# A change to a kernel

A Trainium2 kernel in raw Bass. Each change is traced through the code before it is run; then its result is given, and at the end why.

## The inputs

From the reference program:

~~~python
D_MODEL = 1024
BATCH = 1
SEQ = 512
DEPTH = 1
LRU_WIDTH = D_MODEL * 5 // 4
LRU_HEADS = 10
LRU_HEAD_DIM = LRU_WIDTH // LRU_HEADS
LRU_C = 8.0
LRU_CONV = 4
POOL_WIDTH = D_MODEL
POOL_WINDOWS = (2, 4, 8, 16)
POOL_GROUPS = len(POOL_WINDOWS)
POOL_GROUP_DIM = POOL_WIDTH // POOL_GROUPS
N_BRANCHES = 2
IN_WIDTH = LRU_WIDTH + POOL_WIDTH + N_BRANCHES * D_MODEL
D_FF = D_MODEL * 11 // 4
FFN_CONV = 3
RMS_EPS = 1e-6
SSM_WIDTH = 512
SSM_GROUP = 16
SSM_GROUPS = SSM_WIDTH // SSM_GROUP
SSM_STATE = 64
ATT_HEADS = 8
ATT_HEAD_DIM = 64
ATT_WIDTH = ATT_HEADS * ATT_HEAD_DIM
KV_LATENT = 128
IDX_HEADS = 4
IDX_HEAD_DIM = 64
TOPK_MAX = 256
Q_BLOCK = 128
FFN_HIDDEN = ((-(-8 * D_MODEL // 3) + 255) // 256) * 256
IN_SIZES = (SSM_WIDTH, ATT_WIDTH, KV_LATENT, IDX_HEADS * IDX_HEAD_DIM, IDX_HEAD_DIM, IDX_HEADS, D_MODEL, D_MODEL)
D_IN = sum(IN_SIZES)
EPS = 1e-6
_drawn_inputs = setup_inputs
def setup_inputs(seed=0):
    out = dict(first_inputs(seed))
    for name, value in second_inputs(seed + 1).items():
        if name != "x":
            out[name + "_2"] = value
    return out
def setup_inputs(seed=0):
    import zlib
    import numpy as np
    out = dict(_drawn_inputs(seed))
    spreads = {}
    factors = {'b_gate': 8.0,
     'ba_f': 8.0,
     'bx_f': 8.0,
     'ba_b': 8.0,
     'bx_b': 8.0,
     'b_pool': 8.0,
     'conv_f_b': 7.528,
     'b_mod_2': 5.779,
     'norm1_g_2': 8.0,
     'ssm_a_re_2': 64.0,
     'ssm_a_im_2': 64.0,
     'ssm_log_dt_2': 64.0,
     'ssm_b_re_2': 64.0,
     'ssm_b_im_2': 64.0,
     'ssm_c_re_2': 64.0,
     'ssm_c_im_2': 64.0,
     'b_ssm_glu_2': 46.898,
     'kv_norm_g_2': 8.0,
     'idx_k_norm_g_2': 8.0,
     'norm2_g_2': 3.892}
    for name, (base, spread) in spreads.items():
        noise = np.random.default_rng([zlib.crc32(name.encode()), seed]).standard_normal(out[name].shape)
        drawn = base * np.exp(spread * noise) if base else spread * noise
        out[name] = jnp.asarray(drawn.astype(out[name].dtype))
    for name, factor in factors.items():
        out[name] = (out[name] * factor).astype(out[name].dtype)
    return out
~~~

## The kernel

This version passes the check below. Parts that the changes do not touch are left out, as marked.

~~~python
from contextlib import ExitStack
import numpy as np
import concourse.bass as bass
from concourse import mybir
F32 = mybir.dt.float32
F32R = mybir.dt.float32r
ALU = mybir.AluOpType
ACT = mybir.ActivationFunctionType
S = 512
UB = 8
NRAW = 3
NHL = 3
LOOK = 2
NBLK = 1976
NUNIT = NBLK // UB
EPS = 1e-6
NEG = -3.0e38
BIG = 1.0e30
NBANK = 8
VECS = [
    ("g_mix", 8), ("b_gate", 16), ("conv_a_w", 40), ("conv_a_b", 10),
    ("ba_f", 10), ("bx_f", 10), ("ba_b", 10), ("bx_b", 10), ("lam_f", 10), ("lam_b", 10),
    ("b_pool", 8), ("pool_scale", 8), ("g_ffn", 8), ("conv_f_w", 132), ("conv_f_b", 44),
    ("g_final", 8), ("c_2", 8), ("b_mod_2", 48), ("norm1_g_2", 8), ("ssm_a_re_2", 16),
    ("ssm_a_im_2", 16), ("ssm_log_dt_2", 16), ("ssm_d_2", 4), ("b_ssm_glu_2", 16),
    ("kv_norm_g_2", 1), ("idx_k_norm_g_2", 1), ("norm2_g_2", 8), ("final_g_2", 8),
]
VOFF = {}
NV = 0
# ... lines 30 to 32 left out
SMALL = [("t0", 20), ("t1", 20), ("t2", 20), ("t3", 20), ("half8", 20), ("neg8", 20), ("mag", 16),
# ... lines 34 to 37 left out
SOFF = {}
# ... lines 39 to 43 left out
MIX = []
# ... lines 45 to 62 left out
FIRST_IN = [("w_in", 0), ("w_in", 10), ("w_in", 1), ("w_in", 11)]
FIRST_UP = [("w_up", 0), ("w_up", 22), ("w_up", 1), ("w_up", 23)]
FIRST_IN_2 = [("w_in_2", 0), ("w_in_2", 1), ("w_in_2", 2), ("w_in_2", 3)]
FIRST_FFN_2 = [("w_ffn_gate_2", 0), ("w_ffn_up_2", 0), ("w_ffn_gate_2", 1), ("w_ffn_up_2", 1)]
UP_STEPS = (0, 0, 1, 1, 0, 1) + (0, 1, 1, 0, 1) * 3 + (0,)
MOD_FROM = 3
ORDER = (
# ... lines 70 to 73 left out
ROOTS = [1, 2, 3, "ki", "ck", 5, 6]
class Book:
    def __init__(self):
        self.events, self.gone, self.home, self.before, self.real = {}, {}, {}, {}, False
    def note(self, name, event):
        if self.real:
            assert self.events[name] == event, name
        else:
            assert name not in self.events, name
            self.events[name] = event
    def free(self, name, event):
        if not self.real:
            self.gone.setdefault(name, []).append(event)
    def at(self, *name):
        return self.events[name] if self.real else self.events.get(name, (None, 0))
    def freed(self, *name):
        most = {}
        for b in self.before[name]:
            for sem, n in self.gone[b] if self.real else self.gone.get(b, ()):
                if n > most.get(id(sem), (sem, 0))[1]:
                    most[id(sem)] = (sem, n)
        return list(most.values())
class Sig:
    def __init__(self, book, sem, by=1):
        self.book, self.sem, self.by, self.n = book, sem, by, 0
    def tick(self, name=None, *freed):
        self.n += self.by
        if name:
            self.book.note(name, (self.sem, self.n))
        self.release(*freed)
        return self.sem, self.by
    def note(self, *name):
        self.book.note(name, (self.sem, self.n))
    def release(self, *freed):
        for f in freed:
            self.book.free(f, (self.sem, self.n))
    def now(self):
        return self.sem, self.n
class Eng:
    def __init__(self, eng):
        self.eng, self.seen = eng, {}
    def wait_ge(self, *events):
        for sem, value in events:
            if value > self.seen.get(id(sem), 0):
                self.seen[id(sem)] = value
                self.eng.wait_ge(sem, value)
class Counting:
    def done(self, *args, **kw):
        return self
    then_inc = wait_ge = matmul = transpose = activation = preload_act_table = dma_start = done
    tensor_tensor = tensor_scalar = scalar_tensor_tensor = tensor_tensor_scan = tensor_copy = done
    reciprocal = memset = max = match_replace = tensor_tensor_reduce = done
class Units:
    def __init__(self):
        self.blocks, self.next = 0, 0
    def due(self, n):
        out = []
        for b in range(self.blocks, self.blocks + n):
            if b % UB == 0:
                out += range(self.next, min(b // UB + LOOK + 1, NUNIT))
                self.next = max(self.next, min(b // UB + LOOK + 1, NUNIT))
        self.blocks += n
        return out
    def ahead(self):
        u = -(-self.blocks // UB)
        last = min(u + NHL, self.blocks // UB + NHL, NUNIT)
        out = list(range(self.next, last))
        self.next = max(self.next, last)
        return out
class Kit:
    def __init__(self, nc, top, x_d, w_d, mod_d, vec_d, cst_d, inv_d, ssm_d, uk_d, spill_d, tab_d,
                 out_d):
        self.nc = nc
        self.x_d, self.w_d, self.mod_d, self.vec_d, self.cst_d, self.inv_d = (
            x_d, w_d, mod_d, vec_d, cst_d, inv_d)
        self.ssm_d, self.uk_d, self.spill_d, self.tab_d, self.out_d = (
            ssm_d, uk_d, spill_d, tab_d, out_d)
        self.plan = []
        self.book = book = Book()
        self.at, self.freed = book.at, book.freed
        def sig(name, by=1):
            s = Sig(book, top.enter_context(nc.semaphore(name)), by)
            self.sigs.append(s)
            return s
        self.sigs = []
        self.pe_done, self.act_done = sig("pe_done"), sig("act_done")
        self.dve_done, self.pool_done = sig("dve_done"), sig("pool_done")
        self.w_hi, self.w_lo = sig("w_hi"), sig("w_lo")
        self.raw_in = [sig(f"raw_in{i}", 16) for i in range(NRAW)]
        self.mod_in = [sig(f"mod_in{i}", 16) for i in range(2)]
        self.x_in = [sig(f"x_in{i}", 16) for i in range(8)]
        self.vec_in, self.ident_in, self.tri_in, self.inv_in = (
            sig(n, 16) for n in ("vec_in", "ident_in", "tri_in", "inv_in"))
        self.ssm_in, self.uk_in, self.ki_in = (sig(n, 16) for n in ("ssm_in", "uk_in", "ki_in"))
        self.tab_out = sig("tab_out", 16)
        self.tab_in = [sig(f"tab_in{i}", 16) for i in range(3)]
        self.gate_io = [sig(f"gate_io{i}", 16) for i in range(16)]
        self.y_out = [sig(f"y_out{i}", 16) for i in range(2)]
        def sb(name, shape, dt=F32):
            return top.enter_context(nc.sbuf_tensor(name, shape, dt))
        self.banks = [top.enter_context(nc.psum_tensor(f"ps{i}", [128, S], F32))[:, :]
                      for i in range(NBANK)]
        self.raw = sb("raw", [128, NRAW, UB * 128])
        self.whi = sb("whi", [128, NHL, UB * 128], F32R)
        self.wlo = sb("wlo", [128, NHL, UB * 128], F32R)
        self.vec = sb("vec", [128, NV])
        self.cst = sb("cst", [128, 3, 128])
        self.sml = sb("sml", [128, 900])
        self.ident, self.ones, self.tri = (self.cst[:, i, :] for i in range(3))
        self.base = (nc.sbuf_base + 31) // 32 * 32
        self.slots = (nc.sbuf_usable_end - self.base) // (4 * S)
        self.made = {}
        self.bank = {}
    def vc(self, name, j=0, n=1):
        return self.vec[:, VOFF[name] + j:VOFF[name] + j + n]
    def sm(self, name, j=0, n=1):
        return self.sml[:, SOFF[name] + j:SOFF[name] + j + n]
    def place(self, i, n):
        if (i, n) not in self.made:
            self.made[i, n] = [self.nc.alloc_sbuf_tensor_at(
                f"pl_{k}{i}_{n}", [128, n * S], t, offset=self.base + 4 * S * i)[:, :]
                for k, t in (("f", F32), ("r", F32R))]
        return self.made[i, n]
    def sb(self, *name):
        return self.place(*self.book.home[name])[0]
    def sr(self, *name):
        return self.place(*self.book.home[name])[1]
    def ps(self, *name):
        return self.banks[self.bank[name]]
def layout(k):
    home, before = k.book.home, k.book.before
    free = [(i, None) for i in range(k.slots)]
    def put(name, i, n, old):
        assert name not in home, name
        home[name] = (i, n)
        before[name] = [o for o in dict.fromkeys(old) if o is not None]
    def take(*name):
        i, old = free.pop(0)
        put(name, i, 1, [old])
    def run(names, n):
        have = dict(free)
        i = next(i for i in sorted(have) if all(i + j in have for j in range(n)))
        free[:] = [f for f in free if not i <= f[0] < i + n]
        if len(names) == 1:
            put(names[0], i, n, [have[i + j] for j in range(n)])
        else:
            for j, name in enumerate(names):
                put(name, i + j, 1, [have[i + j]])
    def give(*name):
        i, n = home[name]
        free.extend((i + j, name) for j in range(n))
    def pair(*name):
        take(*name, "hi")
        take(*name, "lo")
    def give_pair(*name):
        give(*name, "hi")
        give(*name, "lo")
    def squares(n, m, keep=0):
        take("sq", n, m)
        if m != keep:
            give("sq", n, m)
    def rows(n):
        give("sq", n, 0)
        take("diag", n)
        give("diag", n)
    def normed(n, pairs):
        run([(pairs, m, h) for m in range(8) for h in ("hi", "lo")], 16)
        for m in range(8):
            take("nf", n, m)
            give("nf", n, m)
# ... lines 244 to 303 left out
    def constants():
        for _ in range(8):
            yield
        run([("trig",)], 2)
        take("tq", 0)
        take("tq", 1)
        yield
        run([("tabw",)], 2)
        for _ in range(16):
            yield
        for n in (("tabw",), ("tq", 0), ("tq", 1), ("trig",)):
            give(*n)
    consts = constants()
    for _ in range(8):
        next(consts)
    def glu_1(j):
        give("up", 22 + j)
        pair("act1", j)
        give("up", j)
    for j in range(22):
        take("up", j)
        if j:
            glu_1(j - 1)
        take("up", 22 + j)
        for _ in range(UP_STEPS[j]):
            next(consts, None)
    glu_1(21)
    for m in range(8):
        give_pair("h2", m)
    run([("ssm",)], 6)
    run([("uk",)], 2)
    for m in range(8):
        squares("g", m)
        squares(3, m)
# ... lines 338 to 359 left out
        def outputs(s):
            give("q1", s)
            give("q3", s)
            if s % 4 == 3:
                pair("ys", s // 4)
                give("xs", s // 4)
# ... lines 366 to 428 left out
        def scores(hh):
            for t in (3, 2, 1, 0):
                take("fs", hh, t)
                if t in (2, 0):
                    yield
# ... lines 434 to 452 left out
    def gates():
        for g in range(16):
            for _ in range(3):
                yield
            take("gate", g)
            give("gate", g)
            yield
    def glu():
        for m in range(8):
            take("sg", m)
            take("side", m)
            for _ in range(3):
                yield
            give("sg", m)
            yield
# ... lines 468 to 500 left out
def tensor_engine(k, T):
    at, sb, sr, done = k.at, k.sb, k.sr, k.pe_done
    matmul, transpose = T.eng.matmul, T.eng.transpose
    free = [(i, None) for i in range(NBANK - 1)]
    ready = set()
    k.plan.clear()
    def take(*tile):
        i, old = free.pop(0)
        k.bank[tile] = i
        k.book.before[tile] = [old] if old else []
        T.wait_ge(*k.freed(*tile))
        return k.banks[i]
    def give(*tile):
        free.append((k.bank[tile], tile))
    def block(tile, kk, pair, out, start, stop):
        u, j = divmod(len(k.plan), UB)
        k.plan.append((tile[0], kk, tile[1]))
        c = slice(128 * j, 128 * j + 128)
        wh, wl = k.whi[:, u % NHL, c], k.wlo[:, u % NHL, c]
        if j == 0:
            T.wait_ge(at("w_lo", u))
        T.wait_ge(at(pair, kk, "hi"))
        matmul(out, wh, sr(pair, kk, "hi"), start=start, stop=False)
        matmul(out, wl, sr(pair, kk, "hi"), start=False, stop=False)
        T.wait_ge(at(pair, kk, "lo"))
        mm = matmul(out, wh, sr(pair, kk, "lo"), start=False, stop=stop)
        if stop or j == UB - 1:
            mm.then_inc(*done.tick(tile if stop else None))
        if j == UB - 1:
            done.note("unit", u)
    def tile(w, m, ks, pair):
        if (w, m) in ready:
            return
        out = take(w, m)
        for kk in ks:
            block((w, m), kk, pair, out, kk == ks[0], kk == ks[-1])
        give(w, m)
    def first(tiles, pair):
        outs = []
        for kk in range(8):
            for n, t in enumerate(tiles):
                if kk == 0:
                    outs.append(take(*t))
                block(t, kk, pair, outs[n], kk == 0, kk == 7)
        for t in tiles:
            give(*t)
            ready.add(t)
    def squares_sum(norms, rows=128):
        b = take("sums", norms[0])
        for n in norms:
            T.wait_ge(at("sq_sum", n))
        T.wait_ge(at("ones"))
        for i, n in enumerate(norms):
            for t in range(4):
                c = 4 * i + t
                mm = matmul(b[:, c:c + 1], sb("sq", n, 0)[0:rows, 128 * t:128 * t + 128],
                            k.ones[0:rows, 0:1], start=True, stop=True)
        mm.then_inc(*done.tick(("sums", norms[0]), *[("sq", n, 0) for n in norms]))
        give("sums", norms[0])
    def to_rows(n):
        b = take("rows", n)
        T.wait_ge(at("diag", n))
        matmul(b, k.ones, sb("diag", n), start=True, stop=True).then_inc(
            *done.tick(("rows", n), ("diag", n)))
        give("rows", n)
# ... lines 566 to 598 left out
    def mod_sum(j):
        T.wait_ge(at("mod_acc", 8 * j + 7))
        for q in range(8):
            mm = matmul(k.banks[7][:, 8 * j + q:8 * j + q + 1],
                        sb("macc")[:, 128 * q:128 * q + 128], k.ones[:, 0:1],
                        start=True, stop=True)
        mm.then_inc(*done.tick(("mod_sum", j)))
    k.bank["mod_sum",] = 7
    steps = 0
    def mod_step():
        nonlocal steps
        if steps and steps % 8 == 0:
            mod_sum(steps // 8 - 1)
        steps += 1
# ... lines 613 to 623 left out
    def turn_b(c):
        b = take("s5_turn", c)
        T.wait_ge(at("s5_b"))
        for j in range(4):
            mm = transpose(b[:, 128 * j:128 * j + 128],
                           k.ssm[:, c, 4 * j:4 * j + 4, :].rearrange("p s n -> p (s n)"), k.ident)
        mm.then_inc(*done.tick(("s5_turn", c)))
        give("s5_turn", c)
# ... lines 632 to 731 left out
        def latent(hh):
            rows = slice(64 * (hh % 2), 64 * (hh % 2) + 64)
            b = take("ql_ps", hh)
            T.wait_ge(at("qt", hh // 2), at("uk"))
            matmul(b, k.uk[rows, 0, 128 * (hh // 2):128 * (hh // 2) + 128],
                   sb("qt", hh // 2)[rows], start=True, stop=True).then_inc(
                *done.tick(("ql_ps", hh), *([("qt", hh // 2)] if hh % 2 else [])))
            give("ql_ps", hh)
        def scores(hh):
            for t in (3, 2, 1, 0):
                b = take("sc", hh, t)
                T.wait_ge(at("ql", hh), at("ck"))
                matmul(b[:, 0:128 * (t + 1)], sb("ql", hh)[:, 128 * t:128 * t + 128],
                       sb("ck")[:, 0:128 * (t + 1)], start=True, stop=True).then_inc(
                    *done.tick(("sc", hh, t), *([("ql", hh)] if t == 0 else [])))
                if t in (2, 0):
                    give("sc", hh, t + 1)
                    give("sc", hh, t)
                    yield
# ... lines 751 to 786 left out
    def gates():
        for g in range(16):
            b = take("w_in_2", 12 + g)
            for i in range(8):
                block(("w_in_2", 12 + g), i, "u", b, i == 0, i == 7)
                if i in (1, 3, 5):
                    yield
            give("w_in_2", 12 + g)
            yield
    def glu():
        for m in range(8):
            bs = [take("w_ssm_glu_2", 8 + m), take("w_ssm_glu_2", m)]
            for b, o in zip(bs, (8 + m, m)):
                for i in range(4):
                    block(("w_ssm_glu_2", o), i, "ys", b, i == 0, i == 3)
                    if i == 1:
                        yield
                give("w_ssm_glu_2", o)
                yield
# ... lines 806 to 816 left out
    squares_sum([5])
    to_rows(5)
    first(FIRST_FFN_2, "h5")
    for j in range(22):
        tile("w_ffn_gate_2", j, range(8), "h5")
        tile("w_ffn_up_2", j, range(8), "h5")
    done.release(*[("h5", i, h) for i in range(8) for h in ("hi", "lo")])
    for m in range(8):
        tile("w_ffn_down_2", m, range(22), "act2")
    squares_sum([6])
    to_rows(6)
    assert len(k.plan) == NBLK
def scalar_engine(k, A):
    at, sb, sr, ps, freed, vc, sm, done = k.at, k.sb, k.sr, k.ps, k.freed, k.vc, k.sm, k.act_done
    act = A.eng.activation
    units = Units()
    def halves(due):
        for u in due:
            A.wait_ge(at("raw", u))
            if u >= NHL:
                A.wait_ge(at("unit", u - NHL))
            act(k.whi[:, u % NHL, :], k.raw[:, u % NRAW, :], ACT.Copy).then_inc(
                *k.w_hi.tick(("w_hi", u)))
    def weights(n):
        halves(units.due(n))
    def square(n, m, src, made, scale=1.0, last=False):
        if last:
            A.eng.preload_act_table(ACT.Sqrt)
        A.wait_ge(at(*made), *freed("sq", n, m))
        act(sb("sq", n, m), src, ACT.Square, scale=scale).then_inc(*done.tick(("sq", n, m)))
    def root(n, width):
        A.wait_ge(at("sums", n))
        act(sm("r", 4 * ROOTS.index(n), 4), ps("sums", n)[:, 0:4], ACT.Sqrt, bias=EPS,
            scale=1.0 / width).then_inc(*done.tick(("root", n), ("sums", n)))
    def rounded(pair, m, src, made):
        A.wait_ge(at(*made), *freed(pair, m, "hi"))
        act(sr(pair, m, "hi"), src, ACT.Copy).then_inc(*done.tick((pair, m, "hi")))
    def normed(n, pair, shift=None):
        halves(units.ahead())
        for m in range(8):
            A.wait_ge(at("nf", n, m), *freed(pair, m, "hi"))
            if shift:
                act(sr(pair, m, "hi"), sb("nf", n, m), ACT.Identity, bias=shift(m)).then_inc(
                    *done.tick((pair, m, "hi")))
            else:
                act(sr(pair, m, "hi"), sb("nf", n, m), ACT.Copy).then_inc(
                    *done.tick((pair, m, "hi")))
        weights(32)
    for m in range(4):
        A.eng.dma_start(sb("x0", m), k.x_d[m]).then_inc(*k.x_in[m].tick(("x0", m)))
    for m in range(8):
        square(1, m, sb("x0", m), ("x0", m), last=m == 7)
    A.wait_ge(at("vec"), at("ident"), at("tri"))
    root(1, 1024)
# ... lines 871 to 874 left out
    def gate_a(m):
        weights(8)
        A.wait_ge(at("w_in", 18 + m), *freed("ga", m))
        act(sb("ga", m), ps("w_in", 18 + m), ACT.Sigmoid, bias=vc("b_gate", m)).then_inc(
            *done.tick(("ga", m), ("w_in", 18 + m)))
    for kind, i in MIX:
        if kind == "ga":
            gate_a(i)
        elif kind == "pool":
# ... lines 884 to 886 left out
            A.wait_ge(at("w_in", 10 + i), at("pl_zero", i))
            act(sb("pl", i)[:, w // 2:w // 2 + S], ps("w_in", 10 + i), ACT.Copy).then_inc(
                *done.tick(("pl_in", i), ("w_in", 10 + i)))
        elif kind == "lru_in":
# ... lines 891 to 893 left out
            act(sb("xa", i), ps("w_in", i), ACT.Identity, bias=vc("conv_a_b", i),
                scale=vc("conv_a_w", 20 + i)).then_inc(*done.tick(("xa_tap", i)))
        elif kind == "lru":
            weights(4)
# ... lines 898 to 902 left out
            for d in range(2):
                A.wait_ge(at("rr", d, i), at("lam"), *freed("th", d, i))
                act(sb("th", d, i), sb("rr", d, i), ACT.Tanh,
                    scale=sm("half8", 10 * d + i)).then_inc(*done.tick(("th", d, i)))
            for d in range(2):
                A.wait_ge(at("th", d, i))
                act(sb("rr", d, i), sb("rr", d, i), ACT.Exp,
                    scale=sm("neg8", 10 * d + i)).then_inc(*done.tick(("decay", d, i)))
            for d in range(2):
                A.wait_ge(at("th", d, i))
# ... lines 913 to 922 left out
    def constants():
        act(sm("dt", 0, 16), vc("ssm_log_dt_2", 0, 16), ACT.Exp).then_inc(*done.tick(("s5_dt",)))
        yield
        yield
        A.wait_ge(at("s5_decay"))
        act(sm("mag", 0, 16), sm("ang", 0, 16), ACT.Exp).then_inc(*done.tick(("s5_mag",)))
        yield
        yield
        A.wait_ge(at("s5_angles"))
        act(sm("ps", 0, 16), sm("rr", 0, 16), ACT.Sin).then_inc(*done.tick(("s5_sin",)))
        act(sm("pc", 0, 16), sm("kk", 0, 16), ACT.Sin).then_inc(*done.tick(("s5_cos",)))
        yield
# ... lines 935 to 945 left out
    act(sm("cond", 0, 8), vc("c_2", 0, 8), ACT.Silu).then_inc(*done.tick(("cond",)))
    def up(j):
        if j not in (0, 1, 22, 23):
            weights(8)
        A.wait_ge(at("w_up", j), *freed("up", j))
        act(sb("up", j), ps("w_up", j), ACT.Identity, bias=vc("conv_f_b", j),
            scale=vc("conv_f_w", 44 + j)).then_inc(*done.tick(("up_tap", j)))
    def gelu(j):
        A.wait_ge(at("up", j))
        act(sb("up", j), sb("up", j), ACT.Gelu_apprx_tanh).then_inc(*done.tick(("gelu", j)))
    for j in range(22):
        up(j)
# ... lines 958 to 961 left out
    for m in range(8):
# ... lines 963 to 965 left out
        if m == 5:
            for c in range(2):
                A.wait_ge(at("s5_turn", c), *freed("ssm"))
                act(k.bt[:, c].rearrange("p j n -> p (j n)"), ps("s5_turn", c),
                    ACT.Copy).then_inc(*done.tick(("s5_bt", c), ("s5_turn", c)))
    root(3, 1024)
    A.wait_ge(at("mean2"))
    act(sm("r2", 0, 4), sm("r2", 0, 4), ACT.Sqrt, bias=EPS, scale=1.0 / 1024).then_inc(
        *done.tick(("root2",)))
    normed(3, "u", lambda m: sm("mod", m))
    for j in range(4):
        A.wait_ge(at("w_in_2", j), *freed("xs", j))
        act(sb("xs", j), ps("w_in_2", j), ACT.Copy).then_inc(
            *done.tick(("xs", j), ("w_in_2", j)))
    def s5():
        def outputs(s):
            if s % 4 == 3:
                j = s // 4
                A.wait_ge(at("s5_skip", j))
                act(sb("xs", j), sb("xs", j), ACT.Gelu_apprx_tanh).then_inc(
                    *done.tick(("s5_gelu", j)))
                rounded("ys", j, sb("xs", j), ("s5_gelu", j))
# ... lines 988 to 995 left out
        yield
    def proj(tile, w, scale=1.0, made=None):
        weights(8)
        A.wait_ge(at("w_in_2", w), *freed(*tile))
        act(sb(*tile), ps("w_in_2", w), ACT.Copy, scale=scale).then_inc(
            *done.tick(made or tile, ("w_in_2", w)))
    def dsa():
# ... lines 1003 to 1010 left out
        act(sm("wi", 0, 16).rearrange("p (t n) -> p t n", t=4),
            ps("kw_turn").rearrange("p (t n) -> p t n", t=4)[:, :, 64:68], ACT.Copy,
            scale=0.5).then_inc(*done.tick(("wi",), ("kw_turn",)))
        yield
        root("ki", 64)
# ... lines 1016 to 1019 left out
        for t in (3, 2, 1):
# ... lines 1021 to 1026 left out
            for rnd in (2, 5, 8, 11, 14):
# ... lines 1028 to 1035 left out
                elif t == 3 and rnd == 8:
                    A.wait_ge(at("ck_turn"), *freed("nat"))
                    act(sb("nat"), ps("ck_turn"), ACT.Copy).then_inc(
                        *done.tick(("nat",), ("ck_turn",)))
                yield
# ... lines 1041 to 1043 left out
        def latent(hh):
            A.wait_ge(at("ql_ps", hh), *freed("ql", hh))
            act(sb("ql", hh), ps("ql_ps", hh), ACT.Copy).then_inc(
                *done.tick(("ql", hh), ("ql_ps", hh)))
        def scores(hh):
            for t in (3, 2, 1, 0):
                kmax = 128 * (t + 1)
                A.wait_ge(at("p_max", hh, t))
                act(sb("fs", hh, t)[:, 0:kmax], sb("fs", hh, t)[:, 0:kmax], ACT.Exp,
                    bias=sm("nm", 4 * (hh % 2) + t),
                    accum_out=sm("rsm", 4 * (hh % 2) + t)).then_inc(*done.tick(("p_exp", hh, t)))
                if t in (2, 0):
                    yield
# ... lines 1057 to 1059 left out
        for hh in range(8):
# ... lines 1061 to 1064 left out
            for t in (3, 2, 1, 0):
# ... lines 1066 to 1069 left out
                act(k.pt[:, 0:t + 1, 128 * t:128 * t + 128],
                    ps("p_turn", hh, t)[:, 0:kmax].rearrange("p (k n) -> p k n", n=128),
                    ACT.Copy).then_inc(*done.tick(("pt", hh, t), ("p_turn", hh, t)))
            yield
            A.wait_ge(at("o_ps", hh), *freed("o", hh))
            act(sb("o", hh), ps("o_ps", hh), ACT.Copy).then_inc(
                *done.tick(("o", hh), ("o_ps", hh)))
            yield
            if hh % 2:
                rounded("att", hh // 2, ps("att_ps", hh // 2), ("att_ps", hh // 2))
    def gates():
        for g in range(16):
# ... lines 1082 to 1088 left out
            A.wait_ge(at("gate", g))
            A.eng.dma_start(k.spill_d[g], sb("gate", g)).then_inc(
                *k.gate_io[g].tick(("gate_out", g), ("gate", g)))
            yield
# ... lines 1093 to 1133 left out
def vector_engine(k, V):
    at, sb, sr, ps, freed, vc, sm, done = k.at, k.sb, k.sr, k.ps, k.freed, k.vc, k.sm, k.dve_done
    tt, ts, stt = V.eng.tensor_tensor, V.eng.tensor_scalar, V.eng.scalar_tensor_tensor
    scan, copy, memset = V.eng.tensor_tensor_scan, V.eng.tensor_copy, V.eng.memset
    reciprocal = V.eng.reciprocal
    def add_square(n, m, last=7):
        if m:
            V.wait_ge(at("sq", n, m), at("sq", n, 0), done.now())
            tt(sb("sq", n, 0), sb("sq", n, 0), sb("sq", n, m), ALU.add).then_inc(
                *done.tick(("sq_sum", n) if m == last else None, ("sq", n, m)))
    def diagonal(n, cols, made):
        V.wait_ge(at(*made), *freed("diag", n))
        tt(sb("diag", n).rearrange("p (t n) -> p t n", t=4),
           k.ident.unsqueeze(1).broadcast_to([128, 4, 128]),
           cols.unsqueeze(2).broadcast_to([128, 4, 128]), ALU.mult).then_inc(
            *done.tick(("diag", n)))
    def inverse(n):
        r = sm("r", 4 * ROOTS.index(n), 4)
        V.wait_ge(at("root", n))
        reciprocal(r, r).then_inc(*done.tick(("inv_rms", n)))
    def rest(pair, m, src, *freed_by):
        V.wait_ge(at(pair, m, "hi"), *freed(pair, m, "lo"))
        tt(sr(pair, m, "lo"), src, sr(pair, m, "hi").bitcast(F32), ALU.subtract).then_inc(
            *done.tick((pair, m, "lo"), *freed_by))
    def halves(pair, m, src, *freed_by):
        V.wait_ge(done.now(), *freed(pair, m, "hi"))
        copy(sr(pair, m, "hi"), src).then_inc(*done.tick((pair, m, "hi")))
        rest(pair, m, src, *freed_by)
    def normed(n, pair, xname, made, gain, shift=None):
        for m in range(8):
            V.wait_ge(at("rows", n), at(*made, m), *freed("nf", n, m))
            stt(sb("nf", n, m), sb(xname, m), gain(m), ps("rows", n), ALU.mult,
                ALU.mult).then_inc(*done.tick(("nf", n, m), *([("rows", n)] if m == 7 else [])))
            if shift:
                V.wait_ge(at(pair, m, "hi"), *freed(pair, m, "lo"))
                stt(sr(pair, m, "lo"), sb("nf", n, m), shift(m), sr(pair, m, "hi").bitcast(F32),
                    ALU.add, ALU.subtract).then_inc(*done.tick((pair, m, "lo"), ("nf", n, m)))
            else:
                rest(pair, m, sb("nf", n, m), ("nf", n, m))
# ... lines 1173 to 1209 left out
    def lru_in(i):
        xa, u = sb("xa", i), ps("w_in", i)
        V.wait_ge(at("xa_tap", i))
        for q, o, s in ((0, slice(2, S), slice(0, S - 2)), (1, slice(1, S), slice(0, S - 1)),
                        (3, slice(0, S - 1), slice(1, S))):
            if q:
                V.wait_ge(done.now())
            stt(xa[:, o], u[:, s], vc("conv_a_w", 10 * q + i), xa[:, o], ALU.mult,
                ALU.add).then_inc(*done.tick(("xa", i) if q == 3 else None,
                                             *([("w_in", i)] if q == 3 else [])))
        halves("xp", i, xa)
# ... lines 1221 to 1241 left out
    def pool(t):
# ... lines 1243 to 1257 left out
        V.wait_ge(done.now())
        tt(prev[:, 0:S], prev[:, 0:S], f0[:, w // 2:w // 2 + S], ALU.subtract).then_inc(
            *done.tick())
        halves("pooled", t, prev[:, 0:S], ("pl", t), ("inv",))
    def pool_mix(t):
        V.wait_ge(at("w_pool", t), *freed("mix", t))
        ts(sb("mix", t), ps("w_pool", t), vc("b_pool", t), vc("pool_scale", t), ALU.add,
           ALU.mult).then_inc(*done.tick(None, ("w_pool", t)))
        halves("yb", t, sb("mix", t), ("mix", t))
    def branch_b(m):
        V.wait_ge(at("tb_gate", m), at("p_b", m))
        tt(sb("tb", m), ps("p_b", m), sb("tb", m), ALU.mult).then_inc(
            *done.tick(("tb", m), ("p_b", m)))
# ... lines 1271 to 1281 left out
    def bc(ap, n):
        return ap.unsqueeze(2).broadcast_to([128, 16, n])
    def constants():
# ... lines 1285 to 1309 left out
        V.wait_ge(done.now())
        ts(rr, rr, 3.1415925, -3.1415925, ALU.min, ALU.max).then_inc(*done.tick())
        V.wait_ge(done.now())
        ts(kk, rr, -1.0, None, ALU.mult).then_inc(*done.tick())
        V.wait_ge(done.now())
        tt(kk, kk, rr, ALU.min).then_inc(*done.tick())
        V.wait_ge(done.now())
        ts(kk, kk, float(np.pi / 2), None, ALU.add).then_inc(*done.tick(("s5_angles",)))
# ... lines 1318 to 1341 left out
        for l in range(8):
# ... lines 1343 to 1345 left out
            V.wait_ge(done.now())
            tt(pc[l + 1], ta, tb, ALU.subtract).then_inc(*done.tick())
            stt(pn[l + 1], pc[l], 2.0, pn[l], ALU.mult, ALU.mult).then_inc(*done.tick())
            if l == 3:
# ... lines 1350 to 1359 left out
        for l in range(5):
# ... lines 1361 to 1365 left out
            V.wait_ge(done.now())
            tt(ctab[:, :, hi], ctab[:, :, hi], tv[:, :, 0:n], ALU.subtract).then_inc(*done.tick())
            tt(stab[:, :, hi], stab[:, :, lo], bc(pc[l], n), ALU.mult).then_inc(*done.tick())
            tt(t2v[:, :, 0:n], ctab[:, :, lo], bc(pn[l], n), ALU.mult).then_inc(*done.tick())
# ... lines 1370 to 1373 left out
        for s in range(16):
# ... lines 1375 to 1377 left out
            for l in range(5, 9):
# ... lines 1379 to 1384 left out
                V.wait_ge(done.now())
                stt(tc[:, hi], tc[:, lo], pcl, q1[:, lo], ALU.mult, ALU.subtract).then_inc(
                    *done.tick())
                stt(tn[:, hi], tn[:, lo], pcl, q2[:, lo], ALU.mult, ALU.add).then_inc(
# ... lines 1389 to 1423 left out
    inverse(2)
    diagonal(2, sm("r", 4, 4), ("inv_rms", 2))
    normed(2, "h2", "x", ("x", 2), lambda m: vc("g_ffn", m))
    def up(j):
        f, b = sb("up", j), ps("w_up", j)
        V.wait_ge(at("up_tap", j))
        stt(f[:, 1:S], b[:, 0:S - 1], vc("conv_f_w", j), f[:, 1:S], ALU.mult, ALU.add).then_inc(
            *done.tick())
        V.wait_ge(done.now())
        stt(f[:, 0:S - 1], b[:, 1:S], vc("conv_f_w", 88 + j), f[:, 0:S - 1], ALU.mult,
            ALU.add).then_inc(*done.tick(("up", j), ("w_up", j)))
    def glu_1(j):
        g = sb("up", j)
        V.wait_ge(at("gelu", j), at("up", 22 + j))
        tt(g, g, sb("up", 22 + j), ALU.mult).then_inc(*done.tick(None, ("up", 22 + j)))
        halves("act1", j, g, ("up", j))
    for j in range(22):
        up(j)
        if j:
            glu_1(j - 1)
        if j >= MOD_FROM:
            mod_step()
        up(22 + j)
        if j >= MOD_FROM:
            mod_step()
        for _ in range(UP_STEPS[j]):
            next(consts, None)
    glu_1(21)
    def s5_matrices():
        tv = sb("sq5", 0).rearrange("p (s n) -> p s n", s=16)
        t2v = sb("sq5", 1).rearrange("p (s n) -> p s n", s=16)
# ... lines 1455 to 1461 left out
        V.wait_ge(done.now())
        tt(bre, bre, t2v, ALU.subtract).then_inc(*done.tick())
        tt(bim, bim, tv, ALU.add).then_inc(*done.tick())
        ts(k.ssm[:, 3], k.ssm[:, 3], -1.0, None, ALU.mult).then_inc(
# ... lines 1466 to 1511 left out
        def outputs(s):
            if s % 4 == 3:
                j = s // 4
                V.wait_ge(at("s5_y", j), at("xs", j))
                stt(sb("xs", j), sb("xs", j), vc("ssm_d_2", j), ps("s5_y", j), ALU.mult,
                    ALU.add).then_inc(*done.tick(("s5_skip", j), ("s5_y", j)))
# ... lines 1518 to 1551 left out
    def dsa():
# ... lines 1553 to 1567 left out
        for t in (3, 2, 1):
# ... lines 1569 to 1584 left out
            for rnd in range(16):
                V.wait_ge(done.now())
                V.eng.max(m8, cur).then_inc(*done.tick())
                if rnd < 15:
                    V.wait_ge(done.now())
                    V.eng.match_replace(wk, m8, cur, -3.4e38).then_inc(*done.tick())
                    cur = wk
                if rnd in (2, 5, 8, 11, 14):
# ... lines 1593 to 1611 left out
            V.wait_ge(equal)
            scan(wk, e1, e1, 0.0, ALU.add, ALU.max).then_inc(*done.tick())
            V.wait_ge(done.now(), missing)
            stt(e1, wk, need, e1, ALU.is_le, ALU.mult).then_inc(*done.tick())
# ... lines 1616 to 1656 left out
    def glu():
        for m in range(8):
            yield
            yield
            yield
            V.wait_ge(at("glu_gate", m), at("w_ssm_glu_2", m))
            stt(sb("side", m), ps("w_ssm_glu_2", m), vc("b_ssm_glu_2", m), sb("side", m), ALU.add,
                ALU.mult).then_inc(*done.tick(("glu_out", m), ("w_ssm_glu_2", m)))
            yield
# ... lines 1666 to 1677 left out
    def gated_add(col, m, w, old, new, n):
        V.wait_ge(at(w, m), at("x", old, m))
        stt(sb("x", m), ps(w, m), sm("mod", col + m), sb("x", m), ALU.mult, ALU.add).then_inc(
            *done.tick(("x", new, m), (w, m)))
        add_square(n, m)
# ... lines 1683 to 1689 left out
        V.wait_ge(at("silu", j), at("w_ffn_up_2", j))
        tt(sb("f2", j), ps("w_ffn_up_2", j), sb("f2", j), ALU.mult).then_inc(
            *done.tick(("f2", j), ("w_ffn_up_2", j)))
        rest("act2", j, sb("f2", j), ("f2", j))
    for m in range(8):
        gated_add(40, m, "w_ffn_down_2", 5, 6, 6)
    inverse(6)
    diagonal(6, sm("r", 4 * ROOTS.index(6), 4), ("inv_rms", 6))
    for m in range(8):
        V.wait_ge(at("rows", 6), at("x", 6, m))
        stt(sb("x", m), sb("x", m), vc("final_g_2", m), ps("rows", 6), ALU.mult,
            ALU.mult).then_inc(*done.tick(("x", 7, m)))
def gpsimd_engine(k, P):
    at, sb, sr, freed, done = k.at, k.sb, k.sr, k.freed, k.pool_done
    tt = P.eng.tensor_tensor
    units = Units()
    def halves(due):
        for u in due:
            h = k.whi[:, u % NHL, :].bitcast(F32)
            P.wait_ge(at("w_hi", u))
            tt(k.wlo[:, u % NHL, :], k.raw[:, u % NRAW, :], h, ALU.subtract).then_inc(
                *k.w_lo.tick(("w_lo", u)))
    def weights(n):
        halves(units.due(n))
    def normed():
        halves(units.ahead())
        weights(32)
    P.eng.dma_start(k.vec[:, :], k.vec_d).then_inc(*k.vec_in.tick(("vec",)))
    P.eng.dma_start(k.ident, k.cst_d[0]).then_inc(*k.ident_in.tick(("ident",)))
    P.eng.dma_start(k.tri, k.cst_d[1]).then_inc(*k.tri_in.tick(("tri",)))
    normed()
    for kind, i in MIX:
        if kind == "bb":
            weights(16)
        elif kind == "ga" or (kind in ("pool", "lru_in") and i > 1):
            weights(8)
        elif kind == "lru":
# ... lines 1727 to 1734 left out
    def s5():
        def outputs(s):
            if s % 4 == 3:
                j = s // 4
                P.wait_ge(at("ys", j, "hi"), *freed("ys", j, "lo"))
                tt(sr("ys", j, "lo"), sb("xs", j), sr("ys", j, "hi").bitcast(F32),
                   ALU.subtract).then_inc(*done.tick(("ys", j, "lo"), ("xs", j)))
        for s in range(16):
            q1, q2, q3, q4 = (sb(f"q{i}", s) for i in (1, 2, 3, 4))
# ... lines 1744 to 1746 left out
            P.wait_ge(at("turn_im", s))
            tt(q3, q3, q4, ALU.subtract).then_inc(*done.tick(("turned_im", s)))
            yield
            P.wait_ge(at("back_re", s))
            tt(q1, q1, q2, ALU.subtract).then_inc(*done.tick(("z_re", s), ("q2", s)))
            P.wait_ge(at("back_im", s))
            tt(q3, q3, q4, ALU.add).then_inc(*done.tick(("z_im", s), ("q4", s)))
# ... lines 1754 to 1778 left out
    def gates():
        while True:
            weights(2)
            yield
    def glu():
        for m in range(8):
            for _ in range(3):
                weights(2)
                yield
            weights(2)
            P.wait_ge(at("glu_out", m), at("sg", m))
            tt(sb("side", m), sb("side", m), sb("sg", m), ALU.mult).then_inc(
                *done.tick(("side", m), ("sg", m)))
            yield
    steps = {"d": dsa(), "s": s5(), "g": gates(), "u": glu()}
    left = 64
    for c in ORDER:
        if c == "g":
            left -= 1
        if c != "g" or left >= 0:
            next(steps[c], None)
    weights(32 + 64)
    normed()
    weights(42 * 8 - 16 + 8 * 22)
def sync_engine(k, Q):
    at, sb, freed = k.at, k.sb, k.freed
    dma = Q.eng.dma_start
    units = Units()
    def load(u):
        if u < NUNIT:
            if u >= NRAW:
                Q.wait_ge(at("w_lo", u - NRAW))
            dma(k.raw[:, u % NRAW, :], k.w_d[u]).then_inc(*k.raw_in[u % NRAW].tick(("raw", u)))
    def weights(n):
        for u in units.due(n):
            load(u + NRAW)
    def normed():
        for u in units.ahead():
            load(u + NRAW)
        weights(32)
    for m in range(4, 8):
        dma(sb("x0", m), k.x_d[m]).then_inc(*k.x_in[m].tick(("x0", m)))
    for u in range(NRAW):
        load(u)
    dma(k.inv, k.inv_d).then_inc(*k.inv_in.tick(("inv",)))
    normed()
    for kind, i in MIX:
        if kind == "bb":
            weights(16)
        elif kind == "ga" or (kind in ("pool", "lru_in") and i > 1):
            weights(8)
        elif kind == "lru":
            weights(4)
        elif kind == "pmix":
            weights(2)
    for m in range(8):
# ... lines 1835 to 1837 left out
        Q.wait_ge(*freed("x", m))
        dma(sb("x", m), k.x_d[m]).then_inc(*k.x_in[m].tick(("x", 1, m)))
    weights(64)
    loads, steps = 0, 0
    def load_mod():
        nonlocal loads
        if loads < 48 and loads <= max(steps, 1):
            u = loads
            Q.wait_ge(*([at("mod_acc", u - 2)] if u > 1 else freed("mring")))
            dma(sb("mring")[:, 1024 * (u % 2):1024 * (u % 2) + 1024], k.mod_d[u]).then_inc(
                *k.mod_in[u % 2].tick(("mod", u)))
            loads += 1
    def constants():
        for _ in range(9):
            yield
        for s in range(16):
            yield
            Q.wait_ge(at("tab_made", s))
            dma(k.tab_d[s], sb("tabw")).then_inc(
                *k.tab_out.tick(("tab_out", s), *([("tabw",)] if s == 15 else [])))
    consts = constants()
# ... lines 1859 to 1872 left out
    Q.wait_ge(*freed("ssm"))
    dma(k.ssm, k.ssm_d).then_inc(*k.ssm_in.tick(("ssm",)))
    Q.wait_ge(*freed("uk"))
    dma(k.uk, k.uk_d).then_inc(*k.uk_in.tick(("uk",)))
    for m in range(8):
        load_mod()
# ... lines 1879 to 1887 left out
    def load_table(s):
        if s < 16:
            Q.wait_ge(*([at("back_im", s - 3)] if s > 2 else freed("tbuf")), at("tab_out", s))
            dma(sb("tbuf")[:, 2 * S * (s % 3):2 * S * (s % 3 + 1)], k.tab_d[s]).then_inc(
                *k.tab_in[s % 3].tick(("tab", s)))
    def s5():
        load_table(0)
        load_table(1)
        for s in range(16):
            load_table(s + 2)
            yield
            yield
            yield
            if s:
                yield
        yield
    def dsa():
# ... lines 1905 to 1911 left out
        Q.wait_ge(at("ki"), at("wi"), at("kw_turn"))
        dma(sb("kw")[64:128], sb("kw")[0:64]).then_inc(*k.ki_in.tick(("ki_2",)))
        yield
        yield
# ... lines 1916 to 1928 left out
    def gates():
        while True:
            weights(2)
            yield
    def load_gate(g):
        Q.wait_ge(at("gate_out", g), *freed("sg", g))
        dma(sb("sg", g), k.spill_d[g]).then_inc(*k.gate_io[g].tick(("sg", g)))
    def glu():
        for m in range(8):
            load_gate(m)
            for _ in range(4):
                weights(2)
                yield
# ... lines 1942 to 1957 left out
    for m in (0, 2, 4, 6):
        Q.wait_ge(at("x", 7, m))
        dma(k.out_d[m], sb("x", m)).then_inc(*k.y_out[0].tick(("y", m)))
    for g in range(16):
        Q.wait_ge(at("sg", g))
    Q.wait_ge(at("y", 6), at("y", 7))
def build(nc, *tensors):
    with ExitStack() as top:
# ... lines 1966 to 1972 left out
        for real in (False, True):
            k.book.real = real
            for s in k.sigs:
                s.n = 0
            def eng(e):
                return Eng(e if real else Counting())
            tensor_engine(k, eng(nc.tensor))
# ... lines 1980 to 2008 left out
    def put(name, a):
        a = np.asarray(a).reshape(-1, 128).T
        vec[:, VOFF[name]:VOFF[name] + a.shape[1]] = a
# ... lines 2012 to 2026 left out
        lo = np.clip(t - wd // 2, 0, S - 1)
        hi = np.clip(t + wd // 2 - 1, 0, S - 1)
# ... lines 2029 to 2044 left out
SHAPES = {"x": (8, 128, S), "w": (NUNIT, 128, UB * 128), "mod": (48, 128, 1024),
          "vec": (128, NV), "cst": (2, 128, 128), "inv": (128, 4, S), "ssm": (128, 4, 16, 32),
          "uk": (128, 2, 512)}
def program(nc):
    aps = [nc.dram_tensor(f"in_{n}", s, F32, kind="ExternalInput").ap() for n, s in SHAPES.items()]
    out = nc.dram_tensor("out_t", (8, 128, S), F32, kind="ExternalOutput").ap()
    spill = nc.dram_tensor("spill", (16, 128, S), F32, kind="Internal").ap()
    tab = nc.dram_tensor("tab", (16, 128, 2 * S), F32, kind="Internal").ap()
    return build(nc, *aps, spill, tab, out)
def kernel(**inputs):
    from concourse import bacc
    from concourse.bass_utils import run_bass_kernel_spmd
    nc = bacc.Bacc("TRN2", target_bir_lowering=False, num_devices=1)
    plan = program(nc)
    arrays = {f"in_{k}": v for k, v in lay_out(inputs, plan).items()}
    r = run_bass_kernel_spmd(nc, [arrays], core_ids=[0])
    y = r.results[0]["out_t"]
    return np.ascontiguousarray(np.asarray(y).reshape(1024, S).T)[None]
~~~

## The check

Each version is built for the chip and then run in the instruction-level simulator with its race detector on. The run must end, and the outputs must be finite and agree with the reference within bounds. A version can fail by a data race, a semaphore race, a deadlock, NaN or inf, wrong values, a read of memory that it has not written, or a refusal by the build. The simulator fills memory that was never written with NaN and refuses most reads of bytes that still belong to an earlier tile.

## Change 1, to the kernel above

~~~diff
--- before.py
+++ after.py
@@ -8,9 +8,9 @@
 ACT = mybir.ActivationFunctionType
 S = 512
 UB = 8
-NRAW = 3
-NHL = 3
-LOOK = 2
+NRAW = 4
+NHL = 4
+NNEG = 2
 NBLK = 1976
 NUNIT = NBLK // UB
 EPS = 1e-6
@@ -124,19 +124,17 @@
     tensor_tensor = tensor_scalar = scalar_tensor_tensor = tensor_tensor_scan = tensor_copy = done
     reciprocal = memset = max = match_replace = tensor_tensor_reduce = done
 class Units:
-    def __init__(self):
-        self.blocks, self.next = 0, 0
+    def __init__(self, depth, first=0):
+        self.blocks, self.next, self.depth = 0, first, depth
     def due(self, n):
         out = []
         for b in range(self.blocks, self.blocks + n):
             if b % UB == 0:
-                out += range(self.next, min(b // UB + LOOK + 1, NUNIT))
-                self.next = max(self.next, min(b // UB + LOOK + 1, NUNIT))
+                out += self.ahead(b)
         self.blocks += n
         return out
-    def ahead(self):
-        u = -(-self.blocks // UB)
-        last = min(u + NHL, self.blocks // UB + NHL, NUNIT)
+    def ahead(self, b=None):
+        last = min((self.blocks if b is None else b) // UB + self.depth, NUNIT)
         out = list(range(self.next, last))
         self.next = max(self.next, last)
         return out
@@ -158,7 +156,8 @@
         self.sigs = []
         self.pe_done, self.act_done = sig("pe_done"), sig("act_done")
         self.dve_done, self.pool_done = sig("dve_done"), sig("pool_done")
-        self.w_hi, self.w_lo = sig("w_hi"), sig("w_lo")
+        self.w_hi, self.w_neg = sig("w_hi"), sig("w_neg")
+        self.w_lo = [sig(f"w_lo{i}", 16) for i in range(NRAW)]
         self.raw_in = [sig(f"raw_in{i}", 16) for i in range(NRAW)]
         self.mod_in = [sig(f"mod_in{i}", 16) for i in range(2)]
         self.x_in = [sig(f"x_in{i}", 16) for i in range(8)]
@@ -173,14 +172,17 @@
             return top.enter_context(nc.sbuf_tensor(name, shape, dt))
         self.banks = [top.enter_context(nc.psum_tensor(f"ps{i}", [128, S], F32))[:, :]
                       for i in range(NBANK)]
-        self.raw = sb("raw", [128, NRAW, UB * 128])
         self.whi = sb("whi", [128, NHL, UB * 128], F32R)
-        self.wlo = sb("wlo", [128, NHL, UB * 128], F32R)
+        self.wneg = sb("wneg", [128, NNEG, UB * 128], F32R)
         self.vec = sb("vec", [128, NV])
         self.cst = sb("cst", [128, 3, 128])
         self.sml = sb("sml", [128, 900])
         self.ident, self.ones, self.tri = (self.cst[:, i, :] for i in range(3))
-        self.base = (nc.sbuf_base + 31) // 32 * 32
+        at = (nc.sbuf_base + 31) // 32 * 32
+        self.raw, self.wlo = (
+            nc.alloc_sbuf_tensor_at(n, [128, NRAW * UB * 128], t, offset=at)[:, :].rearrange(
+                "p (u n) -> p u n", u=NRAW) for n, t in (("raw", F32), ("wlo", F32R)))
+        self.base = at + 4 * NRAW * UB * 128
         self.slots = (nc.sbuf_usable_end - self.base) // (4 * S)
         self.made = {}
         self.bank = {}
@@ -318,8 +320,9 @@
         next(consts)
     def glu_1(j):
         give("up", 22 + j)
-        pair("act1", j)
-        give("up", j)
+        take("act1", j, "hi")
+        home["act1", j, "lo"] = home["up", j]
+        before["act1", j, "lo"] = []
     for j in range(22):
         take("up", j)
         if j:
@@ -516,7 +519,7 @@
         u, j = divmod(len(k.plan), UB)
         k.plan.append((tile[0], kk, tile[1]))
         c = slice(128 * j, 128 * j + 128)
-        wh, wl = k.whi[:, u % NHL, c], k.wlo[:, u % NHL, c]
+        wh, wl = k.whi[:, u % NHL, c], k.wlo[:, u % NRAW, c]
         if j == 0:
             T.wait_ge(at("w_lo", u))
         T.wait_ge(at(pair, kk, "hi"))
@@ -829,7 +832,7 @@
 def scalar_engine(k, A):
     at, sb, sr, ps, freed, vc, sm, done = k.at, k.sb, k.sr, k.ps, k.freed, k.vc, k.sm, k.act_done
     act = A.eng.activation
-    units = Units()
+    units = Units(NHL)
     def halves(due):
         for u in due:
             A.wait_ge(at("raw", u))
@@ -837,6 +840,10 @@
                 A.wait_ge(at("unit", u - NHL))
             act(k.whi[:, u % NHL, :], k.raw[:, u % NRAW, :], ACT.Copy).then_inc(
                 *k.w_hi.tick(("w_hi", u)))
+            if u >= NNEG:
+                A.wait_ge(at("w_lo", u - NNEG))
+            act(k.wneg[:, u % NNEG, :], k.raw[:, u % NRAW, :], ACT.Copy, scale=-1.0).then_inc(
+                *k.w_neg.tick(("w_neg", u)))
     def weights(n):
         halves(units.due(n))
     def square(n, m, src, made, scale=1.0, last=False):
@@ -1436,7 +1443,7 @@
         g = sb("up", j)
         V.wait_ge(at("gelu", j), at("up", 22 + j))
         tt(g, g, sb("up", 22 + j), ALU.mult).then_inc(*done.tick(None, ("up", 22 + j)))
-        halves("act1", j, g, ("up", j))
+        halves("act1", j, g)
     for j in range(22):
         up(j)
         if j:
@@ -1702,13 +1709,12 @@
 def gpsimd_engine(k, P):
     at, sb, sr, freed, done = k.at, k.sb, k.sr, k.freed, k.pool_done
     tt = P.eng.tensor_tensor
-    units = Units()
+    units = Units(NHL)
     def halves(due):
         for u in due:
-            h = k.whi[:, u % NHL, :].bitcast(F32)
-            P.wait_ge(at("w_hi", u))
-            tt(k.wlo[:, u % NHL, :], k.raw[:, u % NRAW, :], h, ALU.subtract).then_inc(
-                *k.w_lo.tick(("w_lo", u)))
+            P.wait_ge(at("w_hi", u), at("w_neg", u))
+            P.eng.dma_start(k.raw[:, u % NRAW, :], k.wneg[:, u % NNEG, :].bitcast(F32),
+                            accum_op=ALU.add).then_inc(*k.w_lo[u % NRAW].tick(("w_lo", u)))
     def weights(n):
         halves(units.due(n))
     def normed():
@@ -1803,18 +1809,17 @@
 def sync_engine(k, Q):
     at, sb, freed = k.at, k.sb, k.freed
     dma = Q.eng.dma_start
-    units = Units()
+    units = Units(NRAW, NRAW)
     def load(u):
-        if u < NUNIT:
-            if u >= NRAW:
-                Q.wait_ge(at("w_lo", u - NRAW))
-            dma(k.raw[:, u % NRAW, :], k.w_d[u]).then_inc(*k.raw_in[u % NRAW].tick(("raw", u)))
+        if u >= NRAW:
+            Q.wait_ge(at("unit", u - NRAW))
+        dma(k.raw[:, u % NRAW, :], k.w_d[u]).then_inc(*k.raw_in[u % NRAW].tick(("raw", u)))
     def weights(n):
         for u in units.due(n):
-            load(u + NRAW)
+            load(u)
     def normed():
         for u in units.ahead():
-            load(u + NRAW)
+            load(u)
         weights(32)
     for m in range(4, 8):
         dma(sb("x0", m), k.x_d[m]).then_inc(*k.x_in[m].tick(("x0", m)))
~~~

### Trace

1. Hunks in order.
 - Constants: NRAW and NHL go from 3 to 4, LOOK disappears, NNEG = 2 appears.
 - `Units`: takes a depth and a first unit, and `due` now calls `ahead(b)`.
 - Signals: `w_lo` becomes four semaphores stepping by 16, and `w_neg` is new.
 - Buffers: `raw` and `wlo` become two views of one range. `wneg` has two slots and `whi` has four. `base` follows the shared range.
 - Layout `glu_1`: `act1 lo` takes the home of `up j`, which is no longer given.
 - PE: `wl` is indexed modulo NRAW.
 - Scalar: a second activation writes `wneg`.
 - Vector: `halves("act1", ...)` no longer frees `up`.
 - GpSimd: the subtraction becomes an accumulating DMA.
 - Sync: reloads wait on `unit`, and its counter starts at 4.

2. Are all units produced once and in order? Scalar and GpSimd use `Units(4)`. The first `ahead()` has blocks = 0 and last = 4, so it gives units 0 to 3. `weights(32)` visits b = 0, 8, 16, 24 with last = 4, 5, 6, 7, so it gives units 4, 5, 6. Sync loads 0 to 3 explicitly, its `ahead()` gives `range(4, 4)`, and `weights(32)` gives 4, 5, 6. Here the three agree. At the end NUNIT = 247, and `min(..., NUNIT)` caps the range, so the removed `if u < NUNIT` is not missed. The last unit, 246, comes at b//8 = 243. GpSimd's printed tail adds 32 from normed, 42*8-16 = 320 and 8*22 = 176, which is 352 + 176 and matches the 44 up/gate tiles of 8 blocks plus 176 down blocks. Sync's tail is left out.

3. Is the shared range overwritten too early? For unit 4, slot 0: sync waits `at("unit", 0)`, noted by PE on the last matmul of unit 0, and reloads. Scalar waits `raw 4`. The Copy into `whi` slot 0 waits `unit 0`, and the `wneg` Copy into slot 0 waits `w_lo 2`. GpSimd waits `w_hi 4` and `w_neg 4`, then issues the accumulate. Both activations have therefore finished reading raw before the DMA rewrites it. PE waits `w_lo 4`, and through it `w_hi`. Unit 100 uses slot 0 in both rings and waits unit 96 and w_lo 98; unit 246 uses slot 2 and wneg slot 0, waiting unit 242 and w_lo 244. No unordered pair remains.

4. The Trainium skill (DMA page) warns that an accumulate reads its destination and writes it later, and that nothing holds the bytes in between. The only other writer of the slot is sync's load. The load for u is complete before (`raw u` at its full 16). The load for u+4 waits `unit u`, which follows `w_lo u`. The warning is met.

5. Can two DMAs fill one `w_lo` semaphore? Accumulate u+4 needs `w_neg u+4`, hence `raw u+4`, hence `unit u`, hence PE's wait for `w_lo u`. One DMA is in flight per semaphore, and values are 16, 32, and so on. The same chain covers `raw_in`. No semaphore race arises.

6. Is the accumulate legal? It is issued from GpSimd, where accumulation belongs, between SBUF ranges. Destination F32 and source `.bitcast(F32)` involve no cast. The shape is [128, 1024] on both sides, and the destination names each element once.

7. Values: `wneg` is the F32R rounding of -raw. If rounding is symmetric it is -hi, and the sum is raw - hi, the old lo. That remainder holds only the low bits of an fp32 value, so the missing second rounding should cost little. The name `wlo` is never written; its bytes are written under `raw`, at the same offset and with the same strides. The simulator follows bytes, so they are written. Whether the builder insists that an F32R operand have an F32R producer is something the Trainium skill does not say. This stays a small risk.

8. Does the new scalar wait on `w_lo(u - 2)` close a cycle? Startup: units 0 and 1 have no wait. Unit 2 waits w_lo 0, which GpSimd issues after w_neg 0, already queued. At point b scalar makes b//8 + 3 and waits w_lo b//8 + 1, which GpSimd owes from its point b - 16. In `normed`, scalar waits for `raw` of the units it makes, for `unit blocks//8 - 1` and for w_lo of the first units ahead, before the roundings. PE needs nothing later for those. `weights(32)` comes after the roundings, so PE can then advance through the units. No cycle in the printed parts.

9. Sync has less slack. Formerly it loaded b//8 + 5 at point b, now b//8 + 3, exactly what scalar needs there. In the MIX loop it has no other waits. In `glu`, `load_gate(m)` waits on a spill written in an earlier phase and on a freed slot before its weights. Three units stay loaded ahead. In `constants` ten yields precede the first wait on `tab_made`. The lines around the x reload and the up loop are left out, so this closes only for what is printed.

10. In-place `act1 lo`: vector does g = g * up, waits `done.now()`, copies hi, waits for hi, then writes `sr(lo)` over g from g and hi. Each element is read and written at the same position with the same width. Gelu by scalar precedes through `at("gelu", j)`. `before` is empty, yet the earlier tenant was already waited on when `up j` was first written. Nobody later names `("up", j)` as predecessor, since it is not given. The slot is next freed under the name `act1 lo`, through `home`.

11. Space: the old weight rings take 3 * 4 KiB * 3 = 36864 bytes. The new ones take 16384 + 16384 + 8192 = 40960, so 4096 more, which is about two slots of 2048. VECS sums to 492, so vec, cst and sml take 1968 + 1536 + 3600 = 7104. With about 208 KiB (212992) usable: old (212992 - 43968) / 2048 = 82 slots, new (212992 - 48064) / 2048 = 80.

12. Does the up phase fit 80? At `glu_1(21)` the old layout peaks at 42 act1 + up + pair = 45. The new one peaks at 44, since `up 43` is given before hi is taken. With x 8, h2 16, mring 4 and trig, tq, tabw 6, the total is 78, plus macc 2 by its 1024 columns = 80. It fits with nothing to spare under these estimates. The old total was 81 of 82. The in-place hunk saves just the slot needed. Other takes and the contiguous `run` of 16 lie in left-out lines, so fragmentation cannot be excluded.

13. Weighing: the ordering chains for the new accumulate all close. The riskiest new access is that DMA over `raw`, closed by `P.wait_ge(at("w_hi", u), at("w_neg", u))` before it and `Q.wait_ge(at("unit", u - NRAW))` after it. Remaining doubts, in the order met, are a builder refusal over two fewer slots or the F32R producer, then a deadlock from sync's smaller lead. No printed line fails, so the forecast is a pass.

Verdict before the run: it passes the check (chance of passing: 75 in 100).

### Result

The version read memory that it had not written, or went out of bounds.

~~~text
RuntimeError: Attempt to read data for sbuf tensor wlo_50 (id: 12) accessed memory that's potentially conflicting with
  - raw_49 (line 183, 
~~~

## Why change 1 failed

Another version passed the same check. Against the failing version (the hunks that bear on the fault; 5 others are left out):

~~~diff
--- before.py
+++ after.py
@@ -172,17 +172,14 @@
             return top.enter_context(nc.sbuf_tensor(name, shape, dt))
         self.banks = [top.enter_context(nc.psum_tensor(f"ps{i}", [128, S], F32))[:, :]
                       for i in range(NBANK)]
-        self.whi = sb("whi", [128, NHL, UB * 128], F32R)
-        self.wneg = sb("wneg", [128, NNEG, UB * 128], F32R)
+        self.raw = sb("raw", [128, NRAW, UB * 128])
+        self.whi = sb("whi", [128, NHI, UB * 128], F32R)
+        self.wlo = sb("wlo", [128, NLO, UB * 128], F32R)
         self.vec = sb("vec", [128, NV])
         self.cst = sb("cst", [128, 3, 128])
         self.sml = sb("sml", [128, 900])
         self.ident, self.ones, self.tri = (self.cst[:, i, :] for i in range(3))
-        at = (nc.sbuf_base + 31) // 32 * 32
-        self.raw, self.wlo = (
-            nc.alloc_sbuf_tensor_at(n, [128, NRAW * UB * 128], t, offset=at)[:, :].rearrange(
-                "p (u n) -> p u n", u=NRAW) for n, t in (("raw", F32), ("wlo", F32R)))
-        self.base = at + 4 * NRAW * UB * 128
+        self.base = (nc.sbuf_base + 31) // 32 * 32
         self.slots = (nc.sbuf_usable_end - self.base) // (4 * S)
         self.made = {}
         self.bank = {}
@@ -519,9 +516,9 @@
         u, j = divmod(len(k.plan), UB)
         k.plan.append((tile[0], kk, tile[1]))
         c = slice(128 * j, 128 * j + 128)
-        wh, wl = k.whi[:, u % NHL, c], k.wlo[:, u % NRAW, c]
+        wh, wl = k.whi[:, u % NHI, c], k.wlo[:, u % NLO, c]
         if j == 0:
-            T.wait_ge(at("w_lo", u))
+            T.wait_ge(at("w_hi", u), at("w_lo", u))
         T.wait_ge(at(pair, kk, "hi"))
         matmul(out, wh, sr(pair, kk, "hi"), start=start, stop=False)
         matmul(out, wl, sr(pair, kk, "hi"), start=False, stop=False)
@@ -832,20 +829,22 @@
 def scalar_engine(k, A):
     at, sb, sr, ps, freed, vc, sm, done = k.at, k.sb, k.sr, k.ps, k.freed, k.vc, k.sm, k.act_done
     act = A.eng.activation
-    units = Units(NHL)
-    def halves(due):
+    his, los = Units(NHI), Units(NLO)
+    def rounded_weights(due, neg):
         for u in due:
             A.wait_ge(at("raw", u))
-            if u >= NHL:
-                A.wait_ge(at("unit", u - NHL))
-            act(k.whi[:, u % NHL, :], k.raw[:, u % NRAW, :], ACT.Copy).then_inc(
+            if u >= NHI:
+                A.wait_ge(at("unit", u - NHI))
+            act(k.whi[:, u % NHI, :], k.raw[:, u % NRAW, :], ACT.Copy).then_inc(
                 *k.w_hi.tick(("w_hi", u)))
-            if u >= NNEG:
-                A.wait_ge(at("w_lo", u - NNEG))
-            act(k.wneg[:, u % NNEG, :], k.raw[:, u % NRAW, :], ACT.Copy, scale=-1.0).then_inc(
+        for u in neg:
+            A.wait_ge(at("raw", u))
+            if u >= NLO:
+                A.wait_ge(at("unit", u - NLO))
+            act(k.wlo[:, u % NLO, :], k.raw[:, u % NRAW, :], ACT.Copy, scale=-1.0).then_inc(
                 *k.w_neg.tick(("w_neg", u)))
     def weights(n):
-        halves(units.due(n))
+        rounded_weights(his.due(n), los.due(n))
     def square(n, m, src, made, scale=1.0, last=False):
         if last:
             A.eng.preload_act_table(ACT.Sqrt)
@@ -1709,12 +1708,12 @@
 def gpsimd_engine(k, P):
     at, sb, sr, freed, done = k.at, k.sb, k.sr, k.freed, k.pool_done
     tt = P.eng.tensor_tensor
-    units = Units(NHL)
+    units = Units(NLO)
     def halves(due):
         for u in due:
-            P.wait_ge(at("w_hi", u), at("w_neg", u))
-            P.eng.dma_start(k.raw[:, u % NRAW, :], k.wneg[:, u % NNEG, :].bitcast(F32),
-                            accum_op=ALU.add).then_inc(*k.w_lo[u % NRAW].tick(("w_lo", u)))
+            P.wait_ge(at("w_neg", u))
+            P.eng.dma_start(k.wlo[:, u % NLO, :].bitcast(F32), k.raw[:, u % NRAW, :],
+                            accum_op=ALU.add).then_inc(*k.w_lo[u % NLO].tick(("w_lo", u)))
     def weights(n):
         halves(units.due(n))
     def normed():
~~~

The failing version allocates two tensors over one range: `for n, t in (("raw", F32), ("wlo", F32R))`, both at `offset=at`. Every write goes through one name: sync loads `k.raw[:, u % NRAW, :]`, and the accumulating DMA also has `k.raw[...]` as its destination. Nothing writes `k.wlo`. PE then reads `wl = ... k.wlo[:, u % NRAW, c]`, likely first in unit 0's second matmul. The message gives the rule: a read of sbuf tensor `wlo_50` is refused because the bytes potentially conflict with `raw_49`. Ownership goes by tensor, so waits cannot help.

The repair allocates `self.wlo = sb("wlo", [128, NLO, UB * 128], F32R)` separately. Scalar writes the negated half there, and GpSimd accumulates into `k.wlo[:, u % NLO, :].bitcast(F32)`, a view of the same tensor. PE therefore reads under the writing name. The alias is gone, so this is a cure.

On a chip both names are the same address with the same 4-byte elements, and `w_lo`, then `unit`, order accumulate, read and reload. Only the checker objects (not run on a chip).

Overlapping `pl_f`/`pl_r` views in `place` remain in the passing version. In the printed lines, values written through `sr` are read through `sr`, if need be with `.bitcast(F32)`, and likewise for `sb`.

The trace in hindsight. Step 7 reached the place and closed it wrongly: "The simulator follows bytes, so they are written." Nothing supported that sentence. The same step had just recorded that "The name `wlo` is never written", which is the fault itself. The check's text says that the simulator refuses bytes that still belong to an earlier tile. The code showed the convention too: `rest` reads `sr(pair, m, "hi").bitcast(F32)` where `sb` would give the same address in F32.

The remaining doubt in step 7 went to an F32R producer rule in the builder, the wrong object. Step 13's "No printed line fails" is therefore false: the `wl` read fails on every schedule. That read, and not the DMA over `raw` that step 13 names, was the riskiest new access.

The ordering chains of steps 3 to 5 are sound for the failing version. The space estimate of step 12 recounts to 80 of 80. The failing version was built and got as far as a read in the simulator, so the doubt about two fewer slots is not borne out. No printed hunk of the repair touches the in-place `act1 lo` of step 10, and the message does not concern it.

To carry over. When a change lays two named tensors over the same SBUF bytes, check for each read that the last write of those bytes went through the same tensor; a bitcast view keeps the name, a second allocation at the same offset does not, whatever the semaphores order.
